# A change to a kernel

A Trainium2 kernel in Tile for eight cores. Each change is traced through the code before it is run; then its result is given, and at the end why.

## The inputs

From the reference program:

~~~python
D_MODEL = 2048
BATCH = 1
SEQ = 256
DEPTH = 1
N_META = 16
GRID_W = 64
C_HY = 1024
HY_ORDER = 2
HY_EMB = 33
HY_HID = 64
SHORT_K = 3
C_FN = 1024
FN_GROUPS = 4
C_NA = 1024
NA_HEADS = 16
NA_HEAD_DIM = C_NA // NA_HEADS
NA_KH_MAX = 8
NA_KW = 16
NA_QB = 16
NA_KU = 32
N_BRANCH = 3
EPS = 1e-6
NEG_INF = -1e30
SPLIT_SIZES = ((HY_ORDER + 1) * C_HY, C_HY, C_FN, C_FN, 3 * C_NA, C_NA, N_BRANCH * D_MODEL)
N_IN = sum(SPLIT_SIZES)
kernel_name = 'hybrid_hyena_fnet_natten_encoder'
_drawn_inputs = setup_float32
def setup_float32(seed: int = 0) -> dict:
    key = jax.random.key(0)
    ks = jax.random.split(key, 24)
    def nrm(k, shape, std):
        return std * jax.random.normal(k, shape, jnp.float32)
    L = SEQ + N_META
    decay0 = jnp.linspace(math.log(1e-2) / 1.5, math.log(1e-2) / 0.3, C_HY, dtype=jnp.float32)
    return {
        'x': nrm(ks[0], (BATCH, SEQ, D_MODEL), 1.0),
        'meta_tokens': nrm(ks[1], (N_META, D_MODEL), 1.0),
        'norm_g': 1.0 + nrm(ks[2], (DEPTH, D_MODEL), 0.02),
        'w_in': nrm(ks[3], (DEPTH, D_MODEL, N_IN), D_MODEL ** -0.5),
        'hy_conv_w': nrm(ks[4], (DEPTH, SHORT_K, (HY_ORDER + 1) * C_HY), SHORT_K ** -0.5),
        'hy_conv_b': nrm(ks[5], (DEPTH, (HY_ORDER + 1) * C_HY), 0.02),
        'hy_flt_w1': nrm(ks[6], (DEPTH, HY_EMB, HY_HID), HY_EMB ** -0.5),
        'hy_flt_b1': nrm(ks[7], (DEPTH, HY_HID), 0.1),
        'hy_flt_w2': nrm(ks[8], (DEPTH, HY_HID, HY_HID), HY_HID ** -0.5),
        'hy_flt_b2': nrm(ks[9], (DEPTH, HY_HID), 0.1),
        'hy_flt_w3': nrm(ks[10], (DEPTH, HY_HID, HY_HID), HY_HID ** -0.5),
        'hy_flt_b3': nrm(ks[11], (DEPTH, HY_HID), 0.1),
        'hy_flt_w4': nrm(ks[12], (DEPTH, HY_HID, HY_ORDER * 2 * C_HY), 0.5 * L ** -0.5),
        'hy_flt_freq': 1.0 + nrm(ks[13], (DEPTH, HY_HID), 0.1),
        'hy_decay': jnp.broadcast_to(decay0, (DEPTH, HY_ORDER, 2, C_HY)) + nrm(ks[14], (DEPTH, HY_ORDER, 2, C_HY), 0.1),
        'hy_skip': nrm(ks[15], (DEPTH, HY_ORDER, C_HY), 0.5),
        'na_rpb': nrm(ks[16], (DEPTH, NA_HEADS, 2 * NA_KH_MAX - 1, 2 * NA_KW - 1), 0.1),
        'na_meta_bias': nrm(ks[17], (DEPTH, NA_HEADS, N_META), 0.1),
        'w_branch_a': nrm(ks[18], (DEPTH, C_HY, D_MODEL), C_HY ** -0.5),
        'w_branch_b': nrm(ks[19], (DEPTH, C_FN, D_MODEL), C_FN ** -0.5),
        'w_branch_c': nrm(ks[20], (DEPTH, C_NA, D_MODEL), C_NA ** -0.5),
        'w_out': nrm(ks[21], (DEPTH, D_MODEL, D_MODEL), D_MODEL ** -0.5),
        'final_g': 1.0 + nrm(ks[22], (D_MODEL,), 0.02),
    }
def setup_float32(seed=0):
    import zlib
    import numpy as np
    out = dict(_drawn_inputs(seed))
    spreads = {}
    factors = {'norm_g': 4.802,
     'hy_conv_b': 3.776,
     'na_rpb': 50.936,
     'na_meta_bias': 173.157,
     'final_g': 22.656}
    for name, (base, spread) in spreads.items():
        noise = np.random.default_rng([zlib.crc32(name.encode()), seed]).standard_normal(out[name].shape)
        drawn = base * np.exp(spread * noise) if base else spread * noise
        out[name] = jnp.asarray(drawn.astype(out[name].dtype))
    for name, factor in factors.items():
        out[name] = (out[name] * factor).astype(out[name].dtype)
    return out
def setup_inputs():
    return {k: jnp.asarray(v).astype(jnp.bfloat16) for k, v in setup_float32(0).items()}
~~~

## The kernel

This version passes the check below. Parts that the changes do not touch are left out, as marked.

~~~python
import math
import ml_dtypes
import numpy as np
from concourse import bass, mybir
from concourse.replica_groups import get_cc_xor_peer_info
BF = mybir.dt.bfloat16
F32 = mybir.dt.float32
ACT = mybir.ActivationFunctionType
ALU = mybir.AluOpType
AX = mybir.AxisListType
L = 272
NM = 16
P = 128
ALL = ("core_a", "core_b", "hbm")
def input_shard_spec():
    return {
        "hy_decay": (None, None, None, ALL),
        "hy_skip": (None, None, ALL),
        "na_rpb": (None, ALL, None, None),
        "na_meta_bias": (None, ALL, None),
        "w_branch_a": (None, None, ALL),
        "w_branch_b": (None, None, ALL),
        "w_branch_c": (None, None, ALL),
        "w_out": (None, None, ALL),
        "final_g": (ALL,),
    }
def _bf(a):
    return np.ascontiguousarray(a.astype(np.float32).astype(ml_dtypes.bfloat16))
def _constants():
# ... lines 30 to 32 left out
    fwd = np.stack([np.cos(ang), -np.sin(ang)], axis=1)
    inv = np.stack([np.cos(ang).T / L, -np.sin(ang).T / L], axis=1)
    a2 = 2 * np.pi * pos[:, None] * pos[None, NM:] / L
    seqm = np.stack([np.cos(a2), -np.sin(a2)], axis=1)
    c = np.arange(256, dtype=np.float64)
    ac = 2 * np.pi * c[:, None] * c[None, :] / 256
    s = 0.25 / math.sqrt(L * 256)
    chm = np.stack([np.cos(ac), np.sin(ac)], axis=1) * s
    chm = np.stack([chm[:, :, 0:128], np.roll(chm[:, :, 128:256], 128, axis=0)], axis=0).reshape(2, 256, 256)
    f32 = np.float32
    t = np.linspace(0.0, 1.0, L, dtype=f32)
    bands = 16
    w = (2.0 * math.pi * np.arange(L, dtype=f32) / L)[:, None]
    f = np.linspace(1e-4, bands - 1, bands, dtype=f32)[None, :]
    feats = np.concatenate([t[:, None], np.cos(f * w), -np.sin(f * w)], axis=-1).T
    negt = np.zeros((128, 3), f32)
    for k in range(3):
        n = min(128, L - k * 128)
# ... lines 51 to 55 left out
    mask = np.where(ok, 0.0, -1e30)
    mask = np.concatenate([mask[::-1], mask[::-1]], axis=0)
    flip = np.zeros((128, 128))
    for b in (0, 64):
        flip[b + np.arange(64), b + 63 - np.arange(64)] = 1.0
    def main(m):
        n = m.shape[2]
        return _bf(m[:256].reshape(2, 128, 2, n).transpose(1, 0, 2, 3).reshape(128, 4, n))
    three = {}
    for n, m in (("fwd", fwd), ("inv", inv), ("seqm", seqm)):
        three[n] = main(m)
        three[n + "_t"] = _bf(m[256:])
    blk = _bf(np.arange(128)[:, None] // 8 == np.arange(16)[None, :])
    blk8 = _bf(np.arange(128)[:, None] // 8 == np.arange(128)[None, :] // 8)
    fpad = np.zeros((128, L), f32)
    fpad[:33] = feats
    early = np.concatenate([np.concatenate([negt, np.zeros((128, 1), f32)], 1).view(ml_dtypes.bfloat16),
                            _bf(np.eye(128)), _bf(mask), _bf(flip)], axis=1)
    feat = np.concatenate([_bf(fpad), blk, blk8], axis=1)
    return dict(three, chm=_bf(chm), early=np.ascontiguousarray(early).view(f32), feat=feat)
def kernel(tc, ins, outs):
    nc = tc.nc
    C = {k: nc.inline_tensor(v, name="cst_" + k) for k, v in _constants().items()}
    pid = nc.sync.partition_id()
    pidp = nc.gpsimd.partition_id()
    out = outs[0]
    win = ins["w_in"].rearrange("o (k p) n -> p (o k) n", p=128)
    groups = [list(range(8))]
    E = mybir.EngineType
    with (
        tc.sbuf_pool(name="sb", bufs=1) as sb,
        tc.sbuf_pool(name="wk", bufs=2) as wk,
        tc.psum_pool(name="pz", bufs=3) as pz,
        tc.psum_pool(name="pt", bufs=2) as pt,
        tc.psum_pool(name="pm", bufs=3) as pm,
        tc.manual_schedule(engines={E.SP, E.Pool, E.PE}),
    ):
        def T(shape, name, dt=BF, tag=None):
            return sb.tile(list(shape), dt, name=name, tag=tag or name)
        mm = nc.tensor.matmul
# ... lines 96 to 117 left out
        wz = {}
        def loadw(key, col, n):
            if key not in wz:
                wz[key] = T((128, 16, n), "wz_" + key, tag="xtok" if key == "mb" else None)
            nc.sync.dma_start(out=wz[key][:], in_=win[:, :, bass.ds(col, n)])
        wz["ma"] = T((128, 16, 256), "wz_ma")
        for a, b in ((0, 4), (4, 8), (8, 16)):
            nc.sync.dma_start(out=wz["ma"][:, a:b, :], in_=win[:, a:b, bass.ds(pid * 256 + 10240, 256)])
        nc.sync.dma_start(out=feat[:], in_=C["feat"][:, :])
        nc.sync.dma_start(out=xm[0:16, :], in_=ins["meta_tokens"][:, :])
        xmq = T((128, 256), "xmq")
        nc.sync.dma_start(out=xmq[:], in_=ins["meta_tokens"].rearrange("t (q c) -> (t q) c", q=8))
        w2 = T((64, 64), "w2")
        nc.sync.dma_start(out=w2[:], in_=ins["hy_flt_w2"][0, :, :])
        w3 = T((64, 64), "w3")
        nc.sync.dma_start(out=w3[:], in_=ins["hy_flt_w3"][0, :, :])
        loadw("mc", pid * 256 + 10240 + 4096, 256)
        loadw("u", pid * 128, 128)
        xT = T((128, 16, L), "xT")
        xTs = T((128, 16, L), "xTs")
        ys = {b: T((128, 256), "ys_" + b) for b in "abc"}
        yg = {b: T((128, 8, 256), "yg_" + b) for b in "abc"}
        ms = [T((128, 256), "ms0"), T((128, 128), "ms1"), T((128, 128), "ms2")]
        mg = [T((128, 8, 256), "mg0"), T((128, 8, 128), "mg1"), T((128, 8, 128), "mg2")]
        fT = [T((128, 384), "fT%d" % i) for i in range(2)]
        hs = [T((128, 130), "hs0", F32), T((128, 66), "hs1", F32), T((128, 66), "hs2", F32)]
        hg0 = T((128, 8, 130), "hg0", F32)
        hg1 = T((128, 2, 8, 66), "hg1", F32)
        recvs = [t[:] for t in (yg["a"], yg["b"], yg["c"], *mg, hg0)] + [fT[1][:, 0:L]] + [hg1[:, i] for i in range(2)]
        with tc.collective(replica_groups=groups, shared_outs=recvs, sems=10) as cc:
            def gather(dst, src, i):
                inc = cc.remote_dma_broadcast_einops(dst, src, remote_sem=cc.sems[i], repeat="R p f -> S p R f")
                cc.wait_inc(cc.sems[i], inc, acquire=[dst])
            w1 = T((33, 64), "w1")
            nc.gpsimd.dma_start(out=w1[:], in_=ins["hy_flt_w1"][0, :, :])
            for i, n in enumerate(("hy_flt_b1", "hy_flt_b2", "hy_flt_b3", "hy_flt_freq")):
                nc.gpsimd.dma_start(out=sm[i:1 + i, 0:64], in_=ins[n][:, :])
            fwd = T((128, 3, 2, 384), "fwd")
            inv = T((128, 3, 2, 384), "inv")
            seqm = T((128, 3, 2, 256), "seqm")
            def pad(t):
                nc.gpsimd.memset(t[:, 0:2, :, 272:384], 0.0)
                nc.gpsimd.memset(t[:, 2, :, :], 0.0)
            mhalf = T((128, 2), "mhalf", F32)
            nc.vector.memset(mhalf[:], -0.5)
            ones = T((128, 128), "ones")
            nc.vector.memset(ones[:], 1.0)
            blkf = T((128, 128), "blkf", F32)
            eighth = T((128, 128), "eighth")
# ... lines 167 to 171 left out
            pwarm = pt.tile([128, 256], F32, name="pwarm", tag="tp")
            def warm(n):
                for _ in range(n):
                    mm(pwarm[:], zt[:, 0:128], zt[:], start=True, stop=True)
            junk = xTs[:].rearrange("p k t -> p (k t)")
            msq = T((128, 3), "msq", F32)
# ... lines 178 to 180 left out
            with tc.manual_schedule(engines={E.DVE, E.Activation}):
                warm(15)
                pgx = pt.tile([128, 128], BF, name="pgx", tag="tp")
                nc.scalar.activation(junk[:, 1024:2048], x2[:, 0, 1024:2048], ACT.Square, accum_out=ssq[:, 1:2])
                for t in range(2):
                    for h in range(2):
                        p = pm.tile([128, 8, 128], BF, name="ptx", tag="mx")
# ... lines 188 to 193 left out
                        if h == 0:
                            for q in range(0, 8, 8 - 4 * t):
                                e = q + 8 - 4 * t
                                nc.vector.tensor_tensor(
                                    xT[:, q:e, lo:lo + 128], p[:, q:e, :],
                                    gT[:, q:e].unsqueeze(2).broadcast_to([128, e - q, 128]), ALU.mult)
                        else:
                            for i in range(8):
                                nc.scalar.activation(xT[:, 8 + i, lo:lo + 128], p[:, i, :], ACT.Copy, scale=gT[:, 8 + i:9 + i])
                nc.vector.scalar_tensor_tensor(
                    junk[:, 0:1024], x2[:, 0, 0:1024], 1.0, x2[:, 0, 0:1024], ALU.mult, ALU.mult, accum_out=ssq[:, 0:1])
# ... lines 205 to 207 left out
                MAGIC = 12582912.0
                sins = []
                us_ = {}
                def sine_in(i, w, h_in):
                    ph = pm.tile([64, L], F32, name="ph", tag="mx")
                    mm(ph[:], w[:], h_in, start=True, stop=True)
                    u_ = T((64, L), "mlp_u%d" % i, F32, tag="mlp_u")
                    nc.scalar.activation(u_[:], ph[:], ACT.Identity, bias=fqb[:, i:1 + i], scale=fq[:])
                    us_[i] = u_
                def sine_mod(i):
                    u_ = us_[i]
                    r_ = T((64, L), "mlp_r%d" % i, F32, tag="mlp_r")
                    nc.vector.tensor_scalar(r_[:], u_[:], MAGIC, MAGIC, ALU.add, ALU.subtract)
                    nc.vector.tensor_tensor(u_[:], u_[:], r_[:], ALU.subtract)
                def sine_out(i, h_out):
                    sins.append(nc.scalar.activation(h_out, us_[i][:], ACT.Sin, scale=6.2831845))
                hh = [wk.tile([64, L], BF, name="mlp_h") for _ in range(2)]
                xres = T((128, 2, 256), "xres")
                nc.gpsimd.tensor_copy(xres[:], x2[:, :, bass.ds(pidp * 256, 256)])
                pad(fwd)
                h3 = T((64, 384), "h3")
                nc.gpsimd.memset(h3[:, 272:384], 0.0)
                pad(inv)
                nc.gpsimd.memset(seqm[:, 2, :, :], 0.0)
                pads = {}
                for n in ("upad", "x1pad", "vT"):
                    pads[n] = T((128, 384), n)
                    nc.gpsimd.memset(pads[n][:, 272:384], 0.0)
                qz = T((128, 2, 256), "qz")
                nc.gpsimd.memset(qz[:], 0.0)
                Vz = T((128, 2, 3, 128), "Vz")
                nc.gpsimd.memset(Vz[:], 0.0)
                pes = T((128, 4, 384), "pes")
                nc.gpsimd.memset(pes[:, :, 272:384], 0.0)
                for i in range(2):
                    nc.gpsimd.memset(fT[i][:, 272:384], 0.0)
                def load3(dst, name, n):
                    nc.sync.dma_start(out=dst[:, 0:2, :, 0:n].rearrange("p k c j -> p (k c) j"), in_=C[name][:, :, :])
                    nc.sync.dma_start(out=dst[0:16, 2, :, 0:n], in_=C[name + "_t"][:, :, :])
                cv = T((12, 128), "cv")
                nc.sync.dma_start(
                    out=cv[0:9, :],
                    in_=ins["hy_conv_w"].rearrange("o t (b c) -> (o t b) c", c=1024)[:, bass.ds(pid * 128, 128)])
                nc.sync.dma_start(
                    out=cv[9:12, :],
                    in_=ins["hy_conv_b"].rearrange("o (b c) -> (o b) c", c=1024)[:, bass.ds(pid * 128, 128)])
                loadw("x1", pid * 128 + 1024, 128)
                w4 = T((64, 4, 128), "w4")
                nc.sync.dma_start(
                    out=w4[:],
                    in_=ins["hy_flt_w4"].rearrange("o h (q c) -> (o h) q c", c=1024)[:, :, bass.ds(pid * 128, 128)])
                dec = T((128, 512), "dec")
                nc.sync.dma_start(
                    out=dec[:], in_=ins["hy_decay"].rearrange("a o d c -> a (o d c)")[0, :].partition_broadcast(128))
                skip = T((1, 256), "skip")
                nc.sync.dma_start(out=skip[:], in_=ins["hy_skip"].rearrange("a o c -> a (o c)"))
                loadw("fn", pid * 128 + 4096, 128)
                load3(fwd, "fwd", 272)
                loadw("x2", pid * 128 + 2048, 128)
                load3(inv, "inv", 272)
                loadw("hg", pid * 128 + 3072, 128)
                loadw("q", pid * 128 + 6144, 128)
                loadw("k", pid * 128 + 7168, 128)
                rpt = T((128, 2, 256), "rpt")
                for h in range(2):
                    for lo in range(2):
                        nc.sync.dma_start(
                            out=rpt[64 * lo:64 * lo + 64, h, :],
                            in_=bass.AP(ins["na_rpb"], h * 465 + (5 - lo) * 31 - 48, [[1, 64], [1, 256]]))
                mbt = T((128, 2, 16), "mbt")
                nc.sync.dma_start(
                    out=mbt[:].rearrange("p h m -> p (h m)"),
                    in_=ins["na_meta_bias"].rearrange("a h m -> a (h m)")[0, :].partition_broadcast(128))
                loadw("v", pid * 128 + 8192, 128)
                loadw("ng", pid * 128 + 9216, 128)
                load3(seqm, "seqm", 256)
                chm = T((128, 2, 256), "chm")
                nc.sync.dma_start(out=chm[:], in_=C["chm"].rearrange("h (k p) n -> h p k n", p=128)[bass.ds(pid % 2, 1), :, :, :].rearrange("h p k n -> (h p) k n"))
                loadw("fg", pid * 128 + 5120, 128)
                loadw("mb", pid * 256 + 10240 + 2048, 256)
                wac = T((128, 16, 256), "wb_ac", tag="xT")
                wb = {"a": wac[:, 0:8], "c": wac[:, 8:16], "b": T((128, 8, 256), "wb_b", tag="xm")}
                for b in "acb":
                    nc.sync.dma_start(out=wb[b][:, :, :], in_=ins["w_branch_" + b].rearrange("o (k p) n -> p (o k) n", p=128))
                def zhalf(p, key, c0, lo, h, src=xTs):
                    for i in range(8 * h, 8 * h + 8):
                        mm(p[:, lo:L], wz[key][:, i, c0:c0 + 128], src[:, i, lo:L], start=(i == 0), stop=(i == 15))
                def zproj(key, c0=0, lo=0, between=None):
                    p = pz.tile([128, L], F32, name="pzt", tag="z")
                    zhalf(p, key, c0, lo, 0)
                    if between:
                        between()
                    zhalf(p, key, c0, lo, 1)
                    return p
                tg = {}
                def gate(p, b, m):
                    t = T((128, 256), "tg_%s%d" % (b, m))
                    nc.scalar.activation(t[:], p[:, 16:L], ACT.Tanh, scale=0.5)
                    tg[b, m] = t
                def merge_gate(b, m, between=None):
                    gate(zproj("m" + b, m * 128, 16, between), b, m)
                def short_conv(p, b, o, lo):
                    cw = lambda t: cvT[:, 3 * t + b:1 + 3 * t + b]
                    acc = wk.tile([128, L], F32, name="cacc")
                    nc.scalar.activation(acc[:, lo:L], p[:, lo:L], ACT.Identity, bias=cvT[:, 9 + b:10 + b], scale=cw(1))
                    a = max(lo, 1)
                    nc.vector.scalar_tensor_tensor(acc[:, a:L], p[:, a - 1:L - 1], cw(0), acc[:, a:L], ALU.mult, ALU.add)
                    nc.vector.scalar_tensor_tensor(o[:, lo:L - 1], p[:, lo + 1:L], cw(2), acc[:, lo:L - 1], ALU.mult, ALU.add)
                    nc.vector.tensor_copy(o[:, L - 1:L], acc[:, L - 1:L])
                def gate2(p, name):
                    th = wk.tile([128, 256], F32, name="gth")
                    nc.scalar.activation(th[:], p[:, 16:L], ACT.Tanh, scale=0.5)
                    g = T((128, 256), name)
                    nc.vector.scalar_tensor_tensor(g[:], th[:], 1.0, p[:, 16:L], ALU.add, ALU.mult)
                    return g
                def to_tok(src, name):
                    p = pt.tile([128, 3, 128], BF, name="ptt", tag="tp")
                    for k in range(3):
                        nc.tensor.transpose(p[:, k, :], src[:, k * 128:(k + 1) * 128], ident)
                    t = T((128, 3, 128), name)
                    nc.scalar.activation(t[:], p[:], ACT.Copy)
                    return t
                def spectrum(v, o):
                    V = wk.tile([128, 2, 384], BF, name="Vs")
                    for c in range(2):
                        pv = pm.tile([128, 3, 128], F32, name="pv", tag="mx")
                        for m in range(3):
                            for k in range(3):
                                mm(pv[:, m, :], fwd[:, k, c, m * 128:(m + 1) * 128], v[:, k, :], start=(k == 0), stop=(k == 2))
                        nc.scalar.activation(V[:, c, :], pv[:].rearrange("p a b -> p (a b)"), ACT.Copy)
                    t1 = wk.tile([128, 2, 384], BF, name="sp1")
                    t2 = wk.tile([128, 2, 384], BF, name="sp2")
                    kr = Kf[:, 0, o, :, :].rearrange("p a b -> p (a b)").unsqueeze(1).broadcast_to([128, 2, 384])
                    ki = Kf[:, 1, o, :, :].rearrange("p a b -> p (a b)").unsqueeze(1).broadcast_to([128, 2, 384])
                    nc.vector.tensor_tensor(t1[:], V[:], kr, ALU.mult)
                    nc.vector.tensor_tensor(t2[:], V[:], ki, ALU.mult)
                    R = wk.tile([128, 2, 3, 128], BF, name="spR")
                    Rf = R[:].rearrange("p c a b -> p c (a b)")
                    nc.vector.tensor_tensor(Rf[:, 0, :], t1[:, 0, :], t2[:, 1, :], ALU.add)
                    nc.vector.tensor_tensor(Rf[:, 1, :], t1[:, 1, :], t2[:, 0, :], ALU.subtract)
                    return R
                pe_ = {}
                zs = {}
                def early_gate(b, m, h):
                    if h == 0:
                        pe_[b, m] = pz.tile([128, L], F32, name="pzt", tag="z")
                    zhalf(pe_[b, m], "m" + b, m * 128, 16, h, xT)
                def rescale(b, m):
                    zs[b, m] = T((128, 256), "zs_%s%d" % (b, m))
                    nc.vector.tensor_tensor(zs[b, m][:], pe_[b, m][:, 16:L], rB[:, 16:L], ALU.mult)
                early_gate("a", 0, 0)
                early_gate("a", 1, 0)
                pmt = pt.tile([128, 16, 16], BF, name="pmt", tag="tp")
# ... lines 361 to 365 left out
                early_gate("a", 0, 1)
                nc.vector.tensor_tensor(ssq[:, 0:4:2], ssq[:, 0:4:2], ssq[:, 1:4:2], ALU.add)
                nc.vector.tensor_scalar(msq[:, 0:2], ssq[:, 0:4:2], 1.0 / 2048.0, 1e-6, ALU.mult, ALU.add)
                nc.gpsimd.tensor_tensor(rst[:, 0:2], msq[:, 0:2], mhalf[:], ALU.pow)
                nc.vector.tensor_tensor(
                    xT[:, :, 0:16], pmt[:], gT[:].unsqueeze(2).broadcast_to([128, 16, 16]), ALU.mult)
                early_gate("a", 1, 1)
                pms = pt.tile([128, 1], F32, name="pms", tag="tp")
                mm(pms[:], blkf[:], ssq[:, 4:5], start=True, stop=True)
                psm = pt.tile([128, 128], BF, name="psm", tag="tp")
                nc.tensor.transpose(psm[:], sm[:], ident)
# ... lines 377 to 393 left out
                pB = pt.tile([128, L], F32, name="pB", tag="tp")
# ... lines 395 to 401 left out
                def scale_tokens(c):
                    nc.vector.tensor_tensor(
                        xTs[:, 4 * c:4 * c + 4, :], xT[:, 4 * c:4 * c + 4, :],
                        rB[:].unsqueeze(1).broadcast_to([128, 4, L]), ALU.mult)
# ... lines 406 to 413 left out
                pcv = pt.tile([128, 12], BF, name="pcv", tag="tp")
# ... lines 415 to 427 left out
            def filters():
                for k in range(3):
                    pk = pm.tile([128, 512], F32, name="pk", tag="mx")
                    mm(pk[:], h3[:, k * 128:(k + 1) * 128], w4[:].rearrange("h q c -> h (q c)"), start=True, stop=True)
                    ex = wk.tile([128, 512], F32, name="ex")
                    nc.scalar.activation(ex[:], ad[:], ACT.Exp, scale=negt[:, k:k + 1])
                    nc.vector.tensor_tensor(kk[:, k, :, :].rearrange("p q c -> p (q c)"), pk[:], ex[:], ALU.mult)
                nc.vector.tensor_copy(
                    kk[0:1, 0, :, :].rearrange("p (o d) c -> p o d c", d=2)[:, :, 1, :],
                    skip[:].rearrange("p (o c) -> p o c", o=2))
            def filter_parts(dst, a, b, op):
                for k in range(3):
                    kv = kk[:, k, :, :].rearrange("p (o d) c -> p o d c", d=2)
                    nc.vector.tensor_tensor(dst[:, k, :, :], kv[:, :, a, :], kv[:, :, b, :], op)
            upad, x1pad, vT = pads["upad"], pads["x1pad"], pads["vT"]
            with tc.manual_schedule(engines={E.DVE, E.Activation}):
                pu = zproj("u")
                px1 = zproj("x1", between=filters)
                short_conv(pu, 0, upad, 0)
                filter_parts(ksum, 0, 1, ALU.add)
                filter_parts(kdif, 1, 0, ALU.subtract)
                short_conv(px1, 1, x1pad, 0)
                for b in "ac":
                    for m in range(2):
                        t = T((128, 256), "tg_%s%d" % (b, m))
                        nc.scalar.activation(t[:], zs[b, m][:], ACT.Tanh, scale=0.5)
                        tg[b, m] = t
                pf = zproj("fn")
                nc.scalar.activation(fT[0][:, 0:L], pf[:], ACT.Copy)
            for arm in tc.SwitchCoreId([E.Pool], n=128):
                peer = get_cc_xor_peer_info(arm.logical % 128, 1)
                cc.remote_dma(fT[1][:, 0:L], fT[0][:, 0:L], remote_sem=cc.sems[9], pid=peer.peer_pid,
                              routing_id=peer.peer_routing_id, dma_engine_mask=peer.peer_dma_mask)
            cc.wait_inc(cc.sems[9], 16, acquire=[fT[1][:, 0:L]])
            uT = to_tok(upad, "uT")
            Kf = T((128, 2, 2, 3, 128), "Kf")
            for m in range(3):
                pK = pm.tile([128, 2, 256], F32, name="pK", tag="mx")
                for c in range(2):
                    src = ksum if c == 0 else kdif
                    for k in range(3):
                        mm(pK[:, c, :], fwd[:, k, c, m * 128:(m + 1) * 128],
                           src[:, k, :, :].rearrange("p o c -> p (o c)"), start=(k == 0), stop=(k == 2))
                nc.scalar.activation(Kf[:, 0, :, m, :], pK[:, 0, :].rearrange("p (o c) -> p o c", o=2), ACT.Copy)
                nc.vector.tensor_copy(Kf[:, 1, :, m, :], pK[:, 1, :].rearrange("p (o c) -> p o c", o=2))
            R1 = spectrum(uT, 0)
            px2 = zproj("x2")
            x2 = T((128, L), "x2c")
            short_conv(px2, 2, x2, 16)
            x1T = to_tok(x1pad, "x1T")
            pc = pm.tile([128, 3, 128], F32, name="pc", tag="mx")
            for m in range(3):
                for i in range(6):
                    k, c = i // 2, i % 2
                    mm(pc[:, m, :], inv[:, k, c, m * 128:(m + 1) * 128], R1[:, c, k, :], start=(i == 0), stop=(i == 5))
            z2 = T((128, 3, 128), "z2")
            nc.vector.tensor_tensor(z2[:], pc[:], x1T[:], ALU.mult)
            phg = zproj("hg", 0, 16)
            sg = gate2(phg, "sg_a")
            xga = T((128, 256), "xga")
            nc.vector.scalar_tensor_tensor(xga[:], sg[:], 0.25, x2[:, 16:L], ALU.mult, ALU.mult)
            R2 = spectrum(z2, 1)
            pq = zproj("q", 0, 16)
            nc.scalar.activation(qz[0:64, 0, :], pq[0:64, 16:L], ACT.Copy, scale=0.125)
            nc.vector.tensor_scalar(qz[64:128, 1, :], pq[64:128, 16:L], 0.125, None, ALU.mult)
            pk_ = zproj("k")
            kT = T((128, L), "kT")
            nc.vector.tensor_copy(kT[:], pk_[:])
            pya = pm.tile([128, 256], F32, name="pya", tag="mx")
            for i in range(6):
                k, c = i // 2, i % 2
                mm(pya[:], R2[:, c, k, :], inv[:, k, c, 16:272], start=(i == 0), stop=(i == 5))
            nc.vector.tensor_tensor(ys["a"][:], pya[:], xga[:], ALU.mult)
            gather(yg["a"][:], ys["a"][:], 0)
            rp = T((128, 2, 6, 64), "rp")
            for h in range(2):
                win6 = rpt[:, h, 0:64].unsqueeze(1).broadcast_to([128, 6, 64])
                win6 = bass.AP(win6.tensor, win6.offset, [win6.ap[0], [31, 6], [1, 64]])
                nc.vector.tensor_tensor(rp[:, h], win6, mask.unsqueeze(1).broadcast_to([128, 6, 64]), ALU.add)
            pv_ = zproj("v")
            nc.scalar.activation(vT[:, 0:L], pv_[:], ACT.Copy)
            def scores(h, t):
                ps = pm.tile([128, L], F32, name="ps", tag="mx")
                mm(ps[:], qz[:, h, t * 128:(t + 1) * 128], kT[:], start=True, stop=False)
                mm(ps[:, 16:L], flip, rp[:, h, 2 - 2 * t:6 - 2 * t, :].rearrange("p j c -> p (j c)"), start=False, stop=False)
                mm(ps[:, 0:16], ident, mbt[:, h, :], start=False, stop=True)
                nmx = wk.tile([128, 1], F32, name="nmx")
                nc.vector.tensor_reduce(nmx[:], ps[:], axis=AX.X, op=ALU.max, negate=True)
                pe = pes[:, 2 * h + t, 0:L]
                sme = wk.tile([128, 1], F32, name="sme")
                nc.scalar.activation(pe, ps[:], ACT.Exp, bias=nmx[:], accum_out=sme[:])
                rs = wk.tile([128, 1], F32, name="rs")
                nc.vector.reciprocal(rs[:], sme[:])
                nc.vector.tensor_scalar(pe, pe, rs[:], None, ALU.mult)
            PT = T((128, 2, 3, 256), "PT")
            def probs(h):
                ptp = pt.tile([128, 3, 256], BF, name="ptp", tag="tp")
                for t in range(2):
                    for k in range(3):
                        nc.tensor.transpose(ptp[:, k, t * 128:(t + 1) * 128], pes[:, 2 * h + t, k * 128:(k + 1) * 128], ident)
                if h == 0:
                    nc.scalar.activation(PT[:, h, :, :], ptp[:], ACT.Copy)
                else:
                    nc.vector.tensor_copy(PT[:, h, :, :], ptp[:])
            for h, t in ((0, 0), (0, 1), (1, 0)):
# ... lines 533 to 535 left out
            ptv = pt.tile([128, 3, 128], BF, name="ptv", tag="tp")
# ... lines 537 to 540 left out
            def attend():
                po = pm.tile([128, 256], F32, name="po", tag="mx")
                for i in range(6):
                    h, k = i // 3, i % 3
                    mm(po[:], Vz[:, h, k, :], PT[:, h, k, :], start=(i == 0), stop=(i == 5))
                nc.vector.scalar_tensor_tensor(ys["c"][:], po[:], 0.25, sgc[:], ALU.mult, ALU.mult)
                gather(yg["c"][:], ys["c"][:], 1)
            pfg = zproj("fg", 0, 16, between=lambda: probs(0))
            sgb = gate2(pfg, "sg_b")
            probs(1)
            A = T((128, 3, 256), "A")
            for k in range(3):
                pa = pm.tile([128, 256], F32, name="pa", tag="mx")
                for c in range(2):
                    mm(pa[:], fT[c][:, k * 128:(k + 1) * 128], chm[:, c, :], start=(c == 0), stop=(c == 1))
                nc.vector.tensor_copy(A[:, k, :], pa[:])
            def seq_dft():
                pyb = pm.tile([128, 256], F32, name="pyb", tag="mx")
                for i in range(6):
                    k, c = i // 2, i % 2
                    mm(pyb[:], A[:, k, c * 128:(c + 1) * 128], seqm[:, k, c, :], start=(i == 0), stop=(i == 5))
                nc.vector.tensor_tensor(ys["b"][:], pyb[:], sgb[:], ALU.mult)
                gather(yg["b"][:], ys["b"][:], 2)
            merge_gate("b", 0, between=attend)
            merge_gate("b", 1, between=seq_dft)
            wo = T((128, 16, 256), "wo", tag="wz_ma")
            nc.gpsimd.memset(wo[0:1, 0, 0:1], 0.0)
            nc.sync.dma_start(out=wo[:], in_=ins["w_out"].rearrange("o (k p) n -> p (o k) n", p=128))
            def branches(m, t0, n, dst):
                acc = None
                for b in "acb":
                    p = pm.tile([128, n], F32, name="pb", tag="mx")
                    for r in range(8):
                        nc.tensor.matmul(p[:], wb[b][:, r, m * 128:(m + 1) * 128], yg[b][:, r, t0:t0 + n], start=(r == 0), stop=(r == 7))
                    t = wk.tile([128, 256], F32, name="mt_" + b, tag={"a": "cacc", "c": "gth", "b": "sp1"}[b])[:, 0:n]
                    nc.vector.scalar_tensor_tensor(t, tg[b, m][:, t0:t0 + n], 1.0, p[:], ALU.add, ALU.mult)
                    if acc is None:
                        acc = t
                    elif b == "c":
                        nc.vector.tensor_tensor(acc, acc, t, ALU.add)
                    else:
                        nc.vector.tensor_tensor(dst[:], acc, t, ALU.add)
            branches(0, 0, 256, ms[0])
            gather(mg[0][:], ms[0][:], 3)
            branches(1, 0, 128, ms[1])
            gather(mg[1][:], ms[1][:], 4)
            fg = T((128, 256), "fgain")
            nc.gpsimd.memset(fg[0:1, 0:1], 0.0)
# ... lines 589 to 596 left out
            with tc.manual_schedule(engines={E.DVE, E.Activation}):
                def project(i, t, c0, n, o0):
                    po_ = pm.tile([128, n], F32, name="pout", tag="mx")
                    for m in range(2):
                        for r in range(8):
                            lhs = mg[0][:, r, t * 128:(t + 1) * 128] if m == 0 else mg[1 + t][:, r, :]
                            mm(po_[:], lhs, wo[:, 2 * r + m, c0:c0 + n], start=(m == 0 and r == 0), stop=False)
                    mm(po_[:], ident, xres[:, t, c0:c0 + n], start=False, stop=True)
                    jk = wk.tile([128, 128], BF, name="jk")
                    e = (128, 64, 64)[i] + (o0 > 0)
                    nc.scalar.activation(jk[:, 0:n], po_[:], ACT.Square, accum_out=hs[i][:, e:e + 1])
                    nc.vector.tensor_tensor(hs[i][:].bitcast(BF)[:, o0:o0 + n], po_[:], fg[:, c0:c0 + n], ALU.mult)
# ... lines 609 to 616 left out
                def rms(ssqs, t, k):
                    tot = T((128, 1), "tot%d" % t, F32)
                    jt = T((128, 16), "jt%d" % t, F32)
                    nc.vector.scalar_tensor_tensor(
                        jt[:] if k is None else jt[:].rearrange("p (r e) -> p r e", e=k), ssqs, 1.0 / 2048.0,
                        eps[:, t:t + 1].broadcast_to([128, 16]) if k is None else eps[:, t:t + 1].unsqueeze(2).broadcast_to([128, 8, k]),
                        ALU.mult, ALU.add, accum_out=tot[:])
                    fr_ = T((128, 1), "frs%d" % t, F32)
                    nc.vector.reciprocal(tot[:], tot[:])
                    nc.scalar.activation(fr_[:], tot[:], ACT.Sqrt)
                    return fr_
# ... lines 628 to 631 left out
                def scale(eng, t, r0, r1, fr_):
                    if t == 0:
                        src, dst = h0[:, r0:r1, 0:256], o0[:, r0:r1].rearrange("p r a c -> p r (a c)")
                    else:
                        src, dst = h1[:, :, r0:r1, 0:128].rearrange("p a r c -> p r a c"), o1[:, r0:r1]
                    if eng == "v":
                        nc.vector.tensor_scalar(dst, src, fr_[:], None, ALU.mult)
                    else:
                        nc.scalar.activation(dst, src, ACT.Copy, scale=fr_[:])
                def store(t, r0, r1):
                    nc.sync.dma_start(out=out[0, t * 128:(t + 1) * 128, r0 * 256:r1 * 256],
                                      in_=(o0, o1)[t][:, r0:r1].rearrange("p r a c -> p (r a c)"))
# ... lines 644 to 656 left out
~~~

## The check

Each version is built for the chip and then run in the instruction-level simulator with its race detector on. The run must end, and the outputs must be finite and agree with the reference within bounds. A version can fail by a data race, a semaphore race, a deadlock, NaN or inf, wrong values, a read of memory that it has not written, or a refusal by the build. The simulator fills memory that was never written with NaN and refuses most reads of bytes that still belong to an earlier tile. Tile gives a tile its slot at its first write; tiles of one tag take their slots in the order in which the code first writes them, while other ready work may be reordered; a deadlock over slots is found when the kernel is built.

## Change 1, to the kernel above

~~~diff
--- before.py
+++ after.py
@@ -61,10 +61,19 @@
     def main(m):
         n = m.shape[2]
         return _bf(m[:256].reshape(2, 128, 2, n).transpose(1, 0, 2, 3).reshape(128, 4, n))
-    three = {}
-    for n, m in (("fwd", fwd), ("inv", inv), ("seqm", seqm)):
-        three[n] = main(m)
-        three[n + "_t"] = _bf(m[256:])
+    def main2(m):
+        return _bf(m[:256].reshape(2, 128, -1).transpose(1, 0, 2))
+    def block(parts, rows):
+        out = np.zeros((rows, parts[0][1].shape[1]))
+        for at, m in parts:
+            out[at:at + m.shape[0]] = m
+        return _bf(out)
+    cosf, sinf = fwd[:, 0], fwd[:, 1]
+    fwd = np.concatenate([cosf[:, :256], sinf[:, :256], cosf[:, 256:], np.zeros((L, 16)), sinf[:, 256:]], axis=1)[:, None]
+    three = dict(fwd=main2(fwd), fwd_t=_bf(fwd[256:, 0]), inv=main(inv), seqm=main(seqm))
+    ir, ii = inv[256:, 0], inv[256:, 1]
+    three["inv_r"] = block([(0, ir), (32, ir), (64, ii), (96, ii)], 128)
+    three["seqm_r"] = block([(0, seqm[256:, 0]), (32, seqm[256:, 1])], 64)
     blk = _bf(np.arange(128)[:, None] // 8 == np.arange(16)[None, :])
     blk8 = _bf(np.arange(128)[:, None] // 8 == np.arange(128)[None, :] // 8)
     fpad = np.zeros((128, L), f32)
@@ -143,7 +152,7 @@
         hs = [T((128, 130), "hs0", F32), T((128, 66), "hs1", F32), T((128, 66), "hs2", F32)]
         hg0 = T((128, 8, 130), "hg0", F32)
         hg1 = T((128, 2, 8, 66), "hg1", F32)
-        recvs = [t[:] for t in (yg["a"], yg["b"], yg["c"], *mg, hg0)] + [fT[1][:, 0:L]] + [hg1[:, i] for i in range(2)]
+        recvs = [t[:] for t in (yg["a"], yg["b"], yg["c"], *mg, hg0)] + [fT[1][:, 0:304]] + [hg1[:, i] for i in range(2)]
         with tc.collective(replica_groups=groups, shared_outs=recvs, sems=10) as cc:
             def gather(dst, src, i):
                 inc = cc.remote_dma_broadcast_einops(dst, src, remote_sem=cc.sems[i], repeat="R p f -> S p R f")
@@ -152,12 +161,12 @@
             nc.gpsimd.dma_start(out=w1[:], in_=ins["hy_flt_w1"][0, :, :])
             for i, n in enumerate(("hy_flt_b1", "hy_flt_b2", "hy_flt_b3", "hy_flt_freq")):
                 nc.gpsimd.dma_start(out=sm[i:1 + i, 0:64], in_=ins[n][:, :])
-            fwd = T((128, 3, 2, 384), "fwd")
-            inv = T((128, 3, 2, 384), "inv")
-            seqm = T((128, 3, 2, 256), "seqm")
-            def pad(t):
-                nc.gpsimd.memset(t[:, 0:2, :, 272:384], 0.0)
-                nc.gpsimd.memset(t[:, 2, :, :], 0.0)
+            fwd = T((128, 3, 896), "fwd")
+            inv = T((128, 2, 2, 384), "inv")
+            invr = T((128, 384), "invr")
+            seqm = T((128, 2, 2, 256), "seqm")
+            seqr = T((128, 256), "seqr")
+            Ar = T((128, 128), "Ar")
             mhalf = T((128, 2), "mhalf", F32)
             nc.vector.memset(mhalf[:], -0.5)
             ones = T((128, 128), "ones")
@@ -224,11 +233,14 @@
                 hh = [wk.tile([64, L], BF, name="mlp_h") for _ in range(2)]
                 xres = T((128, 2, 256), "xres")
                 nc.gpsimd.tensor_copy(xres[:], x2[:, :, bass.ds(pidp * 256, 256)])
-                pad(fwd)
+                nc.gpsimd.memset(fwd[:, 0:2, 560:896], 0.0)
+                nc.gpsimd.memset(fwd[:, 2, :], 0.0)
                 h3 = T((64, 384), "h3")
                 nc.gpsimd.memset(h3[:, 272:384], 0.0)
-                pad(inv)
-                nc.gpsimd.memset(seqm[:, 2, :, :], 0.0)
+                nc.gpsimd.memset(inv[:, :, :, 272:384], 0.0)
+                nc.gpsimd.memset(invr[:, 272:384], 0.0)
+                nc.gpsimd.memset(seqr[:], 0.0)
+                nc.gpsimd.memset(Ar[:], 0.0)
                 pads = {}
                 for n in ("upad", "x1pad", "vT"):
                     pads[n] = T((128, 384), n)
@@ -240,10 +252,7 @@
                 pes = T((128, 4, 384), "pes")
                 nc.gpsimd.memset(pes[:, :, 272:384], 0.0)
                 for i in range(2):
-                    nc.gpsimd.memset(fT[i][:, 272:384], 0.0)
-                def load3(dst, name, n):
-                    nc.sync.dma_start(out=dst[:, 0:2, :, 0:n].rearrange("p k c j -> p (k c) j"), in_=C[name][:, :, :])
-                    nc.sync.dma_start(out=dst[0:16, 2, :, 0:n], in_=C[name + "_t"][:, :, :])
+                    nc.gpsimd.memset(fT[i][:, 272 + 32 * i:384], 0.0)
                 cv = T((12, 128), "cv")
                 nc.sync.dma_start(
                     out=cv[0:9, :],
@@ -262,9 +271,14 @@
                 skip = T((1, 256), "skip")
                 nc.sync.dma_start(out=skip[:], in_=ins["hy_skip"].rearrange("a o c -> a (o c)"))
                 loadw("fn", pid * 128 + 4096, 128)
-                load3(fwd, "fwd", 272)
+                nc.sync.dma_start(out=fwd[:, 0:2, 0:560], in_=C["fwd"][:, :, :])
+                nc.sync.dma_start(out=fwd[0:16, 2, 0:560], in_=C["fwd_t"][:, :])
+                for dst, src in ((576, 512), (608, 544), (640, 512), (736, 512), (800, 544)):
+                    nc.gpsimd.tensor_copy(fwd[:, :, dst:dst + 16], fwd[:, :, src:src + 16])
+                nc.gpsimd.tensor_scalar(fwd[:, :, 832:848], fwd[:, :, 544:560], -1.0, None, ALU.mult)
                 loadw("x2", pid * 128 + 2048, 128)
-                load3(inv, "inv", 272)
+                nc.sync.dma_start(out=inv[:, :, :, 0:L].rearrange("p k c j -> p (k c) j"), in_=C["inv"][:, :, :])
+                nc.sync.dma_start(out=invr[:, 0:L], in_=C["inv_r"][:, :])
                 loadw("hg", pid * 128 + 3072, 128)
                 loadw("q", pid * 128 + 6144, 128)
                 loadw("k", pid * 128 + 7168, 128)
@@ -280,7 +294,8 @@
                     in_=ins["na_meta_bias"].rearrange("a h m -> a (h m)")[0, :].partition_broadcast(128))
                 loadw("v", pid * 128 + 8192, 128)
                 loadw("ng", pid * 128 + 9216, 128)
-                load3(seqm, "seqm", 256)
+                nc.sync.dma_start(out=seqm[:].rearrange("p k c j -> p (k c) j"), in_=C["seqm"][:, :, :])
+                nc.sync.dma_start(out=seqr[0:64, :], in_=C["seqm_r"][:, :])
                 chm = T((128, 2, 256), "chm")
                 nc.sync.dma_start(out=chm[:], in_=C["chm"].rearrange("h (k p) n -> h p k n", p=128)[bass.ds(pid % 2, 1), :, :, :].rearrange("h p k n -> (h p) k n"))
                 loadw("fg", pid * 128 + 5120, 128)
@@ -329,22 +344,24 @@
                     return t
                 def spectrum(v, o):
                     V = wk.tile([128, 2, 384], BF, name="Vs")
-                    for c in range(2):
+                    for c, cols in ((0, (0, 128, 512)), (1, (256, 384))):
                         pv = pm.tile([128, 3, 128], F32, name="pv", tag="mx")
-                        for m in range(3):
+                        for m, col in enumerate(cols):
                             for k in range(3):
-                                mm(pv[:, m, :], fwd[:, k, c, m * 128:(m + 1) * 128], v[:, k, :], start=(k == 0), stop=(k == 2))
-                        nc.scalar.activation(V[:, c, :], pv[:].rearrange("p a b -> p (a b)"), ACT.Copy)
-                    t1 = wk.tile([128, 2, 384], BF, name="sp1")
-                    t2 = wk.tile([128, 2, 384], BF, name="sp2")
-                    kr = Kf[:, 0, o, :, :].rearrange("p a b -> p (a b)").unsqueeze(1).broadcast_to([128, 2, 384])
-                    ki = Kf[:, 1, o, :, :].rearrange("p a b -> p (a b)").unsqueeze(1).broadcast_to([128, 2, 384])
-                    nc.vector.tensor_tensor(t1[:], V[:], kr, ALU.mult)
-                    nc.vector.tensor_tensor(t2[:], V[:], ki, ALU.mult)
-                    R = wk.tile([128, 2, 3, 128], BF, name="spR")
-                    Rf = R[:].rearrange("p c a b -> p c (a b)")
-                    nc.vector.tensor_tensor(Rf[:, 0, :], t1[:, 0, :], t2[:, 1, :], ALU.add)
-                    nc.vector.tensor_tensor(Rf[:, 1, :], t1[:, 1, :], t2[:, 0, :], ALU.subtract)
+                                mm(pv[:, m, :], fwd[:, k, col:col + 128], v[:, k, :], start=(k == 0), stop=(k == 2))
+                        n = 128 * len(cols)
+                        nc.scalar.activation(V[:, c, 0:n], pv[:].rearrange("p a b -> p (a b)")[:, 0:n], ACT.Copy)
+                    t1 = wk.tile([128, 2, 256], BF, name="sp1")
+                    t2 = wk.tile([128, 2, 256], BF, name="sp2")
+                    kr = Kf[:, 0, o, :, :].rearrange("p a b -> p (a b)").unsqueeze(1).broadcast_to([128, 2, 256])
+                    ki = Kf[:, 1, o, :, :].rearrange("p a b -> p (a b)").unsqueeze(1).broadcast_to([128, 2, 256])
+                    nc.vector.tensor_tensor(t1[:], V[:, :, 0:256], kr, ALU.mult)
+                    nc.vector.tensor_tensor(t2[:], V[:, :, 0:256], ki, ALU.mult)
+                    R = wk.tile([128, 5, 128], BF, name="spR")
+                    Rf = R[:].rearrange("p a b -> p (a b)")
+                    nc.vector.tensor_tensor(Rf[:, 0:256], t1[:, 0, :], t2[:, 1, :], ALU.add)
+                    nc.vector.tensor_tensor(Rf[:, 256:512], t1[:, 1, :], t2[:, 0, :], ALU.subtract)
+                    nc.vector.tensor_tensor(Rf[:, 512:640], V[:, 0, 256:384], Kr[:, o, :], ALU.mult)
                     return R
                 pe_ = {}
                 zs = {}
@@ -454,22 +471,30 @@
                         tg[b, m] = t
                 pf = zproj("fn")
                 nc.scalar.activation(fT[0][:, 0:L], pf[:], ACT.Copy)
+                nc.scalar.activation(fT[0][:, 288:304], pf[:, 256:L], ACT.Copy)
             for arm in tc.SwitchCoreId([E.Pool], n=128):
                 peer = get_cc_xor_peer_info(arm.logical % 128, 1)
-                cc.remote_dma(fT[1][:, 0:L], fT[0][:, 0:L], remote_sem=cc.sems[9], pid=peer.peer_pid,
+                cc.remote_dma(fT[1][:, 0:304], fT[0][:, 0:304], remote_sem=cc.sems[9], pid=peer.peer_pid,
                               routing_id=peer.peer_routing_id, dma_engine_mask=peer.peer_dma_mask)
-            cc.wait_inc(cc.sems[9], 16, acquire=[fT[1][:, 0:L]])
+            cc.wait_inc(cc.sems[9], 16, acquire=[fT[1][:, 0:304]])
             uT = to_tok(upad, "uT")
-            Kf = T((128, 2, 2, 3, 128), "Kf")
-            for m in range(3):
+            Kf = T((128, 2, 2, 2, 128), "Kf")
+            for m in range(2):
                 pK = pm.tile([128, 2, 256], F32, name="pK", tag="mx")
                 for c in range(2):
                     src = ksum if c == 0 else kdif
                     for k in range(3):
-                        mm(pK[:, c, :], fwd[:, k, c, m * 128:(m + 1) * 128],
+                        mm(pK[:, c, :], fwd[:, k, c * 256 + m * 128:c * 256 + (m + 1) * 128],
                            src[:, k, :, :].rearrange("p o c -> p (o c)"), start=(k == 0), stop=(k == 2))
                 nc.scalar.activation(Kf[:, 0, :, m, :], pK[:, 0, :].rearrange("p (o c) -> p o c", o=2), ACT.Copy)
                 nc.vector.tensor_copy(Kf[:, 1, :, m, :], pK[:, 1, :].rearrange("p (o c) -> p o c", o=2))
+            Kr = T((128, 2, 128), "Kr")
+            pK = pm.tile([128, 256], F32, name="pKr", tag="mx")
+            for i in range(6):
+                k, c = i // 2, i % 2
+                mm(pK[:], fwd[:, k, 640 + 128 * c:768 + 128 * c],
+                   (ksum if c == 0 else kdif)[:, k, :, :].rearrange("p o c -> p (o c)"), start=(i == 0), stop=(i == 5))
+            nc.scalar.activation(Kr[:].rearrange("p o c -> p (o c)"), pK[:], ACT.Copy)
             R1 = spectrum(uT, 0)
             px2 = zproj("x2")
             x2 = T((128, L), "x2c")
@@ -477,9 +502,9 @@
             x1T = to_tok(x1pad, "x1T")
             pc = pm.tile([128, 3, 128], F32, name="pc", tag="mx")
             for m in range(3):
-                for i in range(6):
-                    k, c = i // 2, i % 2
-                    mm(pc[:, m, :], inv[:, k, c, m * 128:(m + 1) * 128], R1[:, c, k, :], start=(i == 0), stop=(i == 5))
+                for i in range(5):
+                    lhs = inv[:, i % 2, i // 2, m * 128:(m + 1) * 128] if i < 4 else invr[:, m * 128:(m + 1) * 128]
+                    mm(pc[:, m, :], lhs, R1[:, i, :], start=(i == 0), stop=(i == 4))
             z2 = T((128, 3, 128), "z2")
             nc.vector.tensor_tensor(z2[:], pc[:], x1T[:], ALU.mult)
             phg = zproj("hg", 0, 16)
@@ -494,9 +519,9 @@
             kT = T((128, L), "kT")
             nc.vector.tensor_copy(kT[:], pk_[:])
             pya = pm.tile([128, 256], F32, name="pya", tag="mx")
-            for i in range(6):
-                k, c = i // 2, i % 2
-                mm(pya[:], R2[:, c, k, :], inv[:, k, c, 16:272], start=(i == 0), stop=(i == 5))
+            for i in range(5):
+                rhs = inv[:, i % 2, i // 2, 16:272] if i < 4 else invr[:, 16:272]
+                mm(pya[:], R2[:, i, :], rhs, start=(i == 0), stop=(i == 4))
             nc.vector.tensor_tensor(ys["a"][:], pya[:], xga[:], ALU.mult)
             gather(yg["a"][:], ys["a"][:], 0)
             rp = T((128, 2, 6, 64), "rp")
@@ -548,17 +573,22 @@
             pfg = zproj("fg", 0, 16, between=lambda: probs(0))
             sgb = gate2(pfg, "sg_b")
             probs(1)
-            A = T((128, 3, 256), "A")
+            A = T((128, 2, 256), "A")
             for k in range(3):
                 pa = pm.tile([128, 256], F32, name="pa", tag="mx")
                 for c in range(2):
                     mm(pa[:], fT[c][:, k * 128:(k + 1) * 128], chm[:, c, :], start=(c == 0), stop=(c == 1))
-                nc.vector.tensor_copy(A[:, k, :], pa[:])
+                if k < 2:
+                    nc.vector.tensor_copy(A[:, k, :], pa[:])
+                else:
+                    for c in range(2):
+                        nc.vector.tensor_copy(Ar[32 * c:32 * c + 32, :], pa[32 * c:32 * c + 32, c * 128:(c + 1) * 128])
             def seq_dft():
                 pyb = pm.tile([128, 256], F32, name="pyb", tag="mx")
-                for i in range(6):
+                for i in range(4):
                     k, c = i // 2, i % 2
-                    mm(pyb[:], A[:, k, c * 128:(c + 1) * 128], seqm[:, k, c, :], start=(i == 0), stop=(i == 5))
+                    mm(pyb[:], A[:, k, c * 128:(c + 1) * 128], seqm[:, k, c, :], start=(i == 0), stop=False)
+                mm(pyb[:], Ar[:], seqr[:], start=False, stop=True)
                 nc.vector.tensor_tensor(ys["b"][:], pyb[:], sgb[:], ALU.mult)
                 gather(yg["b"][:], ys["b"][:], 2)
             merge_gate("b", 0, between=attend)
~~~

### Trace

1. Hunks in order.
 - `_constants`: `fwd` becomes (272, 1, 560); `fwd_t`, `inv_r` (128 rows) and `seqm_r` (64 rows) are built.
 - `recvs`: fT[1] is shared over 0:304.
 - Tiles: fwd (128,3,896), inv and seqm with 2 k-slots, new invr, seqr, Ar.
 - Memsets on Pool follow the new shapes; the fT[1] memset starts at 304.
 - Loads: fwd, inv, invr, seqm, seqr on SP, with five Pool copies and one Pool negation inside fwd.
 - `spectrum`: 5 column blocks, R (128,5,128), tags Vs, sp1, sp2, spR.
 - fT[0] gets a second ACT write at 288:304; the exchange carries 304 columns.
 - Kf has two m-blocks; new Kr from a new "mx" PSUM tile.
 - pc and pya use 5 matmuls per group.
 - A has 2 blocks; the third goes to Ar; pyb uses 5 matmuls.

2. Constant shapes. The concatenation is 256+256+16+16+16 = 560 columns: cos 0:256, sin 256:512, cos tail 512:528, zeros 528:544, sin tail 544:560. `main2` gives (128, 2, 560), matching `fwd[:, 0:2, 0:560]`. `fwd[256:, 0]` is (16, 560), matching `fwd[0:16, 2, 0:560]`. `main(inv)` is (128, 4, 272) in p, (k c), n order, and the inv tile's k stride 768 is twice the c stride 384, so the `(k c)` view merges. `inv_r` is (128, 272) and `seqm_r` (64, 256). `inv` and `seqm` are not rebound before use. The unprinted lines 30 to 32 supply `ang` only upstream of printed `fwd` and `inv`. Shapes agree.

3. Is every byte of fwd written before a matmul reads it? For k = 0, 1: columns 0:560 by DMA, 560:896 by `memset(fwd[:, 0:2, 560:896], 0.0)`. For k = 2: the memset covers all columns, then DMA overwrites partitions 0:16, columns 0:560. The copies land at 576, 608, 640, 736, 800, 832, each 16 wide, all within 560:896 and mutually disjoint. Their sources 512:528 and 544:560 are written on all 128 partitions for k = 0, 1 and 2. The memsets come first in Pool's fixed order, the copies after the DMA by tracked dependency. No hole.

4. Can the Pool copies hang? Pool is manually ordered, so later Pool work, such as the `ALU.pow` into rst, now waits for the fwd DMAs. Those wait for Pool's fwd memset, which is earlier on Pool. SP reaches fwd after cv, x1, w4, dec, skip and fn, and `loadw` gives these keys their own tags; only "mb" reuses "xtok", and it comes later, as do wac and wb_b. No SP item before fwd needs rst. The edge is delay, not a cycle. The Trainium skill's GPSIMD page warns that consecutive Pool instructions do not synchronise the eight cores; here source and destination share partitions, so each core reads only what it or the DMA wrote, and memset and copy likewise stay on one core's partitions.

5. The residual block of V. Columns 512:640 as lhsT give output partitions: 0:16 Vr, 32:48 Vi, 64:80 Vr (576−512 = 64), 96:112 Vi (608−512 = 96), the rest 0. Kr: `fwd[:, k, 640:768]` with ksum gives Re K at 0:16 and at 736−640 = 96; `768:896` with kdif gives Im K at 800−768 = 32 and −Im K at 832−768 = 64. Both accumulate into one pK over i = 0..5, start at 0 and stop at 5; zero columns add 0. The product is VrKr, ViKi, −VrKi, ViKr. invr has rows ir, ir, ii, ii, so the sum is ir(VrKr + ViKi) + ii(ViKr − VrKi). The old `Rf[:, 0]` was t1[0] + t2[1] and `Rf[:, 1]` t1[1] − t2[0]: identical signs.

6. Does any reader touch unwritten V or PSUM? For c = 1, cols has two entries, so pv blocks 0 and 1 are written and `[:, 0:n]` with n = 256 reads exactly these. V[:, 1, 256:384] stays unwritten; readers use `V[:, :, 0:256]` and `V[:, 0, 256:384]`. For c = 0, n = 384 covers all. kr is (128, 256) broadcast to (128, 2, 256), matching the two-block Kf. Closed by the slices.

7. R against inv. Rf 0:256 holds real k = 0, 1; 256:512 imaginary k = 0, 1; 512:640 the residual. For i = 0: k 0, c 0; i = 1: k 1, c 0; i = 2: k 0, c 1; i = 3: k 1, c 1, via `inv[:, i % 2, i // 2, ...]`. i = 4 uses invr. For m = 2, columns 256:384: 256:272 loaded, 272:384 zeroed in both inv and invr. pya's 16:272 is loaded data. Each pc group starts and stops before the next, and the PSUM rule that a start clears bits rather than data leaves finished groups intact.

8. The exchange. fT[0]: 0:272 from pf, 272:288 and 304:384 zero from the Pool memset, 288:304 from `pf[:, 256:L]`. The second ACT write overlaps the memset, an ordering Tile tracks, and pf is held until both reads. fT[1] receives 0:304; its memset starts at 272 + 32 = 304, so the peer's remote write meets no local memset. `recvs`, destination and `acquire` all say 0:304. The semaphore count remains one DMA of 16. Does the width change the partition split? No, both sides still have 128 partitions outermost.

9. The third DFT block. Columns 256:384 of fT make pa rows 0:16 tokens 256..271, 16:32 zero, 32:48 the same tokens, 48:128 zero. For c = 0, Ar[0:32] takes pa[0:32, 0:128]; for c = 1, Ar[32:64] takes pa[32:64, 128:256]. VectorE keeps input and output on the same partitions, starting at 0 and 32. seqr has cos at 0:16 and sin at 32:48, so `mm(pyb[:], Ar[:], seqr[:])` adds both tail terms. Ar 64:128 and seqr 64:128 come from the Pool memsets. i = 0 opens pyb and the Ar matmul closes it; k = 0, 1 match A and seqm's two slots.

10. New operands and names. `nc.gpsimd.tensor_scalar` and the copies touch SBUF only, with 3-D patterns of 16 bf16 per run. The pKr tile is 1 KiB, within a bank, and is drained by ACT before its "mx" slot passes on; PE does not need a fourth slot to reach that drain. Kr is assigned in `kernel` before `spectrum(uT, 0)` is called. Removed `pad` and `load3` have no remaining printed caller.

11. Space, bytes per partition: fwd +768, inv −1536, invr +768, seqm −1024, seqr +512, Ar +256, Kf −1024, Kr +512, A −512, and the sp tags shrink. The sp1 tag still holds mt_b's 1024 bytes. The total falls.

12. Precision: the residual product is rounded once to bf16 and then summed in fp32 PSUM, where previously two products and their sum were each rounded; error does not grow.

13. Weighing: no fault was found. The riskiest new access is the peer's remote write into fT[1] 272:304, closed by `memset(fT[i][:, 272 + 32 * i:384], 0.0)`, followed by the Pool copies waiting on the fwd DMA, closed by the order of SP loads. The remaining doubt lies in a builder check on the new Pool instruction or an unprinted use of an old layout. The forecast is a pass.

Verdict before the run: it passes the check (chance of passing: 88 in 100).

### Result

The version passed the check.

## Why change 1 passed

A near version failed with a data race:

~~~text
concourse.bass_interp.WorkerRaceCondition: Worker process crashed during simulation: 2 (exit code 1), 3 (exit code 1), 5 (exit code 1), 7 (exit code 1)
Worker 2 raised bass_rust.RaceCondition: Multi-core race on fT1_161: prior op issued by core 1, current op issued by core 0 (detected on core 1)
WRITE(fT1_161) without proper synchronization with prior op WRITE(fT1_161) which is core 1 Pool instruction #25, but this WRITE is only synchronized with core 1 Pool instructions through #4.
Prior Instruction I-302 :  PL Memset wait:S[DMAHOSTGEN0_88]>=16 out=[dt.bfloat16@fT1_161_set+272:[[384, 128], [1, 112]]] mode=Const constant=0  layer=timed_kernel
[cut]
~~~

From that version to this one:

~~~diff
--- before.py
+++ after.py
@@ -253,5 +253,5 @@
                 nc.gpsimd.memset(pes[:, :, 272:384], 0.0)
                 for i in range(2):
-                    nc.gpsimd.memset(fT[i][:, 272:384], 0.0)
+                    nc.gpsimd.memset(fT[i][:, 272 + 32 * i:384], 0.0)
                 cv = T((12, 128), "cv")
                 nc.sync.dma_start(
~~~

The likeliest break was the receive buffer. The change widens the exchange to `fT[1][:, 0:304]`, so a peer now writes columns 272:304, which every core used to zero locally.

`nc.gpsimd.memset(fT[i][:, 272 + 32 * i:384], 0.0)` keeps it right: for i = 1 the memset starts at 304, so the two writes share no byte. For i = 0 it still starts at 272, giving the sender zeros at 272:288 beside the ACT copy at 288:304.

The near version kept 272 for both. Its message names Memset I-302 on `fT1_161`, offset 272, 112 columns, core 1 Pool #25, against core 0's write, ordered after core 1's Pool only through #4. The overlap is 272:304.

The rule has two parts. The message shows that the sender's write was not ordered after that memset. By default `cc.wait_inc` only declares that a semaphore will gain a count, and it holds this core's later accesses to the buffers in `acquire=`, not its earlier ones, so it cannot order the earlier memset before the peer's write. In the kernel before the change the send was 0:272 and the memset began at 272, so disjoint columns protected it.

The data also hold: the Kr signs reproduce the old R, the residual copies lie inside zeroed columns, and unwritten PSUM and V columns have no reader.

On a chip. No chip run of this version is shown, and a pass in the simulator leaves that open.

The trace in hindsight. The forecast was right, for the real cause. Step 8 decided it: "so the peer's remote write meets no local memset", with 272 + 32 = 304.

One link in step 4 is false: of the fwd DMAs it says "Those wait for Pool's fwd memset". The first load fills `fwd[:, 0:2, 0:560]` and shares no byte with `fwd[:, 0:2, 560:896]` or `fwd[:, 2, :]`; only the `fwd_t` load overlaps a memset. The no-cycle conclusion survives.

The sizes in step 11 recount correctly; the listed tiles net −1280 bytes. Step 2 rested on left-out lines for `ang`. The pass settles step 13's two doubts for the simulator: a builder check on the Pool instructions and an unprinted use of an old layout.

To carry over. When a change widens a remote write into a shared buffer, check every local write to the added columns, early padding memsets included: `cc.wait_inc` orders later accesses only, so for an earlier local write either the ranges must be disjoint or something must order it before the peer's send.
